# A change to a kernel

A Trainium2 kernel in Tile for eight cores. Each change is traced through the code before it is run; then its result is given, and at the end why.

## The inputs

From the reference program:

~~~python
D_MODEL = 2048
BATCH = 1
SEQ = 256
DEPTH = 1
N_MEM = 256
ATT_HEAD_DIM = 128
ATT_WIDTH = D_MODEL // 2
ATT_HEADS = ATT_WIDTH // ATT_HEAD_DIM
MOBA_BLOCK = 256
MOBA_TOPK = 3
Q_CHUNK = 64
SGU_WIDTH = D_MODEL // 2
SGU_CHUNK = 128
SGU_GROUP_DIM = 128
SGU_GROUPS = SGU_WIDTH // SGU_GROUP_DIM
MEM_HEADS = 4
MEM_WIDTH = D_MODEL // 2
MEM_HEAD_DIM = MEM_WIDTH // MEM_HEADS
N_BRANCH = 3
DN_ALPHA = (2 * DEPTH) ** 0.25
DN_BETA = (8 * DEPTH) ** -0.25
LN_EPS = 1e-5
IN_WIDTHS = (ATT_WIDTH, ATT_WIDTH, ATT_WIDTH, ATT_WIDTH,
             SGU_WIDTH, SGU_WIDTH, SGU_WIDTH,
             MEM_WIDTH, MEM_WIDTH,
             N_BRANCH * D_MODEL)
kernel_name = 'moba_gmlp_memxattn_gated_hybrid'
_first_inputs = setup_float32
_narrow_inputs = setup_float32
~~~

The reference program's inputs, by name, type and shape, before any split over the cores:

~~~text
x: bfloat16 [1, 256, 2048]
mem: bfloat16 [1, 256, 2048]
w_in: bfloat16 [2048, 15360]
w_mem_k: bfloat16 [2048, 1024]
w_mem_v: bfloat16 [2048, 1024]
w_s: bfloat16 [8, 128, 128]
b_s: bfloat16 [8, 128]
ln_v_g: bfloat16 [1024]
ln_v_b: bfloat16 [1024]
w_branch_attn: bfloat16 [1024, 2048]
w_branch_sgu: bfloat16 [1024, 2048]
w_branch_mem: bfloat16 [1024, 2048]
w_out: bfloat16 [2048, 2048]
ln_g: bfloat16 [2048]
ln_b: bfloat16 [2048]
~~~

## The kernel

This version passes the check below.

~~~python
from contextlib import ExitStack
from concourse import mybir
import concourse.bass as bass
from concourse.libnrt import PhysicalAddress, get_dma_mask_from_physical, logical_to_physical_core_id
AF = mybir.ActivationFunctionType
ALU = mybir.AluOpType
AX = mybir.AxisListType
BF = mybir.dt.bfloat16
F32 = mybir.dt.float32
C8 = ("core_a", "core_b", "hbm")
ALPHA = 2.0 ** 0.25
EPS = 1e-5
WBUFS = 8
INFLIGHT = 3
def input_shard_spec():
    return {
        "mem": (None, None, C8),
        "w_mem_k": (None, C8),
        "w_mem_v": (None, C8),
        "w_s": (C8, None, None),
        "b_s": (C8, None),
        "ln_v_g": (C8,),
        "ln_v_b": (C8,),
        "w_branch_attn": (None, C8),
        "w_branch_sgu": (None, C8),
        "w_branch_mem": (None, C8),
        "w_out": (None, C8),
        "ln_g": (C8,),
        "ln_b": (C8,),
    }
def _route(arm, to_rank):
    base = arm.logical - arm.logical % 8
    dst = logical_to_physical_core_id(base + to_rank, arm.node_id_4, trn_type="TRN2")
    return PhysicalAddress.from_phys(dst), get_dma_mask_from_physical(arm.pa.phys, dst)
def _take(mask, n, taken=0):
    picked = [e for e in range(16) if (mask & ~taken) >> e & 1][:n]
    assert len(picked) == n
    return sum(1 << e for e in picked)
def kernel(tc, ins, outs):
    nc = tc.nc
    V, S, G, T = nc.vector, nc.scalar, nc.gpsimd, nc.tensor
    groups = [list(range(8))]
    out = outs[0]
    with (
        tc.sbuf_pool(name="per", bufs=1) as P,
        tc.tile_pool(name="wring", bufs=WBUFS) as WR,
        tc.tile_pool(name="work", bufs=2) as W,
        tc.psum_pool(name="ps", bufs=7) as PS,
        tc.psum_pool(name="pst", bufs=1) as PST,
        ExitStack() as es,
    ):
        def ptile(shape, dt, name):
            return P.tile(shape, dt, name=name)
        memT = ptile([128, 8, 2, 256], BF, "memT")
        Qp = ptile([128, 2, 256], BF, "Qp")
        Kp = ptile([128, 2, 256], BF, "Kp")
        D0 = ptile([128, 2, 2, 128], BF, "D0")
        D1 = ptile([128, 2, 256], BF, "D1")
        D2 = ptile([128, 2, 256], BF, "D2")
        D3 = ptile([128, 2, 256], BF, "D3")
        vst_all = ptile([128, 8, 2, 6], F32, "vst_all")
        Yb = [ptile([128, 8, 256], BF, f"Yall{i}") for i in range(3)]
        Mall = [[ptile([128, 8, 128], BF, f"Mall{i}{c}") for c in range(2)] for i in range(2)]
        zst_all = [ptile([128, 8, 6], F32, f"zst_all{i}") for i in range(2)]
        Fall = [ptile([128, 8, 256], BF, f"Fall{i}") for i in range(2)]
        ident = ptile([128, 128], BF, "ident")
        G.memset(ident[:], 0.0)
        G.affine_select(out=ident[:], in_=ident[:], compare_op=ALU.not_equal, fill=1.0, base=0,
                        pattern=[[-1, 128]], channel_multiplier=1)
        ET = mybir.EngineType
        es.enter_context(tc.manual_schedule(engines={ET.PE, ET.DVE, ET.Activation, ET.Pool, ET.SP}))
        warm = PST.tile([128, 128], BF, name="warm", tag="pst")
        for _ in range(16):
            T.transpose(warm[:], ident[:], ident[:])
        x2 = ins["x"][0]
        w_in = ins["w_in"]
        xn = ptile([128, 2, 2048], BF, "xn")
        loads = []
        def load(dst, src, paced=True, q=nc.sync, ahead=INFLIGHT):
            d = q.dma_start(out=dst, in_=src)
            if paced:
                if len(loads) >= ahead:
                    tc.add_manual_dep(d.ins, loads[-ahead], mybir.DependencyInfo(
                        mybir.DependencyClass.Sync, mybir.DependencyReason.DATA), reason="pace")
                loads.append(d.ins.name)
            return d
        def wtile(name, shape=(128, 8, 256)):
            return WR.tile(list(shape), BF, name=name, tag="w")
        def cols_half(off, hf, name, ahead=INFLIGHT):
            t = wtile(name)
            load(t[:], w_in[hf * 1024:(hf + 1) * 1024, bass.ds(off, 256)].rearrange("(a p) c -> p a c", p=128),
                 ahead=ahead)
            return t
        def load_x(cq):
            load(xn[:, :, cq * 512:(cq + 1) * 512],
                 x2[:, cq * 512:(cq + 1) * 512].rearrange("(t p) d -> p t d", p=128), ahead=5)
        load_x(0)
        load_x(1)
        def unit_off(q, par, hof, even, odd):
            return q.snap(par * ((odd - even) * 1024) + hof + even * 1024)
        apid = nc.scalar.partition_id()
        apar, ahof = nc.scalar.snap(apid % 2), nc.scalar.snap((apid // 2) * 256)
        auo = [unit_off(nc.scalar, apar, ahof, 2, 5), unit_off(nc.scalar, apar, ahof, 0, 1)]
        pid = nc.sync.partition_id()
        par = nc.sync.snap(pid % 2)
        hof = nc.sync.snap((pid // 2) * 256)
        gof = nc.sync.snap(pid * 256)
        suo = [unit_off(nc.sync, par, hof, 2, 5), unit_off(nc.sync, par, hof, 0, 1)]
        wch = []
        def load_chunk(c, q, uo):
            t = wtile(f"wch{c}", (128, 2, 4, 256))
            for u in range(2):
                n = 2 if c == u == 0 else 1
                for i in range(n):
                    w = 4 // n
                    r0 = c * 512 + i * w * 128
                    load(t[:, u, i * w:(i + 1) * w, :],
                         w_in[r0:r0 + w * 128, bass.ds(uo[u], 256)].rearrange("(a p) c -> p a c", p=128), q=q, ahead=6)
            wch.append(t)
        load_chunk(0, nc.scalar, auo)
        load_x(2)
        load_chunk(1, nc.sync, suo)
        load_x(3)
        load_chunk(2, nc.sync, suo)
        load_chunk(3, nc.sync, suo)
        memn = ptile([128, 2, 256], BF, "memn")
        load(memn[:], ins["mem"][0].rearrange("(t p) d -> p t d", p=128), ahead=5)
        uo3, uo2 = unit_off(nc.sync, par, hof, 4, 8), unit_off(nc.sync, par, hof, 3, 6)
        qoff = nc.sync.snap(hof + 7 * 1024)
        qrow = nc.sync.snap(par * 1024)
        wsn = ptile([128, 128], BF, "wsn")
        bsr = ptile([1, 128], BF, "bsr")
        lvg = ptile([128, 128], BF, "lvg")
        lvb = ptile([128, 128], BF, "lvb")
        lg = ptile([128, 256], BF, "lg")
        lb = ptile([128, 256], BF, "lb")
        vpid = nc.vector.partition_id()
        vgof = nc.vector.snap(vpid * 256)
        vpar = nc.vector.snap(vpid % 2)
        vrow = nc.vector.snap(vpar * 8)
        voth = nc.vector.snap(1 - vpar)
        aoth = nc.scalar.snap(1 - apar)
        cmask = ptile([128, 128], F32, "cmask")
        G.memset(cmask[:], 0.0)
        G.affine_select(out=cmask[:], in_=cmask[:], compare_op=ALU.is_ge, fill=-1e30, base=0,
                        pattern=[[-1, 128]], channel_multiplier=1)
        umask = ptile([128, 128], BF, "umask")
        G.memset(umask[:], 1.0)
        G.affine_select(out=umask[:], in_=umask[:], compare_op=ALU.is_ge, fill=0.0, base=0,
                        pattern=[[1, 128]], channel_multiplier=-1)
        onesr = ptile([1, 128], BF, "onesr")
        V.memset(onesr[:], 1.0)
        dia = ptile([128, 2, 128], BF, "dia")
        for i, a2 in enumerate((2.375, 2 * ALPHA - 2.375)):
            V.tensor_scalar(out=dia[:, i, :], in0=ident[:], scalar1=a2, scalar2=None, op0=ALU.mult)
        epst = ptile([128, 1], F32, "epst")
        V.memset(epst[:], EPS)
        with tc.collective(
            replica_groups=groups,
            shared_outs=[memT[:], Qp[:], Kp[:], D0[:], D1[:], D2[:], D3[:], vst_all[:], *[y[:] for y in Yb],
                         *[m[:] for ms in Mall for m in ms], *[z[:] for z in zst_all], *[f[:] for f in Fall]],
            sems=23,
        ) as cc:
            nsem = [0]
            def sem():
                nsem[0] += 1
                return cc.sems[nsem[0] - 1]
            done = sem()
            sent = []
            def bcast(dst, src, pat):
                s = sem()
                inc = cc.remote_dma_broadcast_einops(dst, src, remote_sem=s, repeat=pat, local_sem=done)
                cc.wait_inc(s, inc, acquire=[dst])
                sent.append((nc.gpsimd.remote_dma_broadcast_local_sem_inc, src))
            def transfer(arm, to, mask, s, src, dst):
                pa, _ = _route(arm, to)
                return bass.RemoteDMATransfer(
                    dma_engine_mask=mask, srcs=[src],
                    dsts=[bass.Dst(dst, rid=pa.rid, pnc=pa.pnc, write_sem=s.sem)], alu_op=bass.HOSTGEN_ALU_COPY)
            def pair_send(dst, src_of, dst_of):
                s = sem()
                for arm in tc.SwitchCoreId([ET.Pool], n=128):
                    me = arm.logical % 8
                    mask = _take(_route(arm, me ^ 1)[1], 16)
                    cc.remote_dma_fused([transfer(arm, me ^ 1, mask, s, src_of(me % 2), dst_of(me % 2))], local_sem=done)
                cc.wait_inc(s, 16, acquire=[dst])
                sent.append((16, src_of(0)))
            def exchange(ps, D, name, shape, mine_on_dve):
                st = ptile(shape, BF, name)
                own, oth = (vpar, aoth) if mine_on_dve else (apar, voth)
                e1, e2 = (V.tensor_copy, S.copy) if mine_on_dve else (S.copy, V.tensor_copy)
                e2(out=st[:].unsqueeze(1), in_=ps[:, bass.ds(oth, 1)])
                e1(out=D[:, bass.ds(own, 1)], in_=ps[:, bass.ds(own, 1)])
                pair_send(D[:], lambda p: st[:], lambda p: D[:, p])
            def send_root(t, groups_, lsem, last):
                ss = [sem() for _ in groups_]
                for arm in tc.SwitchCoreId([ET.Pool], n=128):
                    me = arm.logical % 8
                    if me == 0:
                        for s, g in zip(ss, groups_):
                            cc.wait_inc(s, 8 * len(g), acquire=[Fall[t][:, g[0]:g[-1] + 1, :]])
                    else:
                        s = next(s for s, g in zip(ss, groups_) if me in g)
                        m = _take(_route(arm, 0)[1], 8)
                        src = Fall[t][:, 0, :]
                        cc.remote_dma_fused([transfer(arm, 0, m, s, src, Fall[t][:, me, :])], local_sem=lsem)
                        cc.wait_inc(lsem, 8, acquire_for_writing=[src], block_collective=last)
            xT = ptile([128, 16, 256], BF, "xT")
            def tp(cq):
                for hp in range(2):
                    pt = PS.tile([128, 2, 256], BF, name="pt", tag="ps")
                    for a in range(2):
                        for st in range(2):
                            k = cq * 4 + hp * 2 + a
                            T.transpose(pt[:, a, st * 128:(st + 1) * 128], xn[:, st, k * 128:(k + 1) * 128], ident[:])
                    k = cq * 4 + hp * 2
                    (V.tensor_copy if hp == 0 else S.copy)(out=xT[:, k:k + 2, :], in_=pt[:])
            ps0 = PS.tile([128, 2, 256], F32, name="ps0", tag="ps")
            ps1 = PS.tile([128, 2, 256], F32, name="ps1", tag="ps")
            def u0(c):
                for a in range(4 * c, 4 * c + 4):
                    for st in range(2):
                        T.matmul(ps0[:, st, :], lhsT=xT[:, a, st * 128:(st + 1) * 128], rhs=wch[c][:, 0, a % 4, :],
                                 start=(a == 0 and st == 0), stop=(a == 15 and st == 1))
            def u1(c):
                for a in range(4 * c, 4 * c + 4):
                    for ch in range(2):
                        T.matmul(ps1[:, ch, :], lhsT=wch[c][:, 1, a % 4, ch * 128:(ch + 1) * 128], rhs=xT[:, a, :],
                                 start=(a == 0 and ch == 0), stop=(a == 15 and ch == 1))
            tp(0)
            tp(1)
            u0(0)
            u1(0)
            tp(2)
            u0(1)
            u1(1)
            tp(3)
            u0(2)
            u1(2)
            u0(3)
            exchange(ps0[:].rearrange("p s (h c) -> p h s c", h=2), D0, "st0", [128, 2, 128], True)
            u1(3)
            exchange(ps1[:], D1, "st1", [128, 256], False)
            def proj2(ps, ws, hf):
                for a in range(8 * hf, 8 * hf + 8):
                    for ch in range(2):
                        T.matmul(ps[:, ch, :], lhsT=ws[hf][:, a % 8, ch * 128:(ch + 1) * 128], rhs=xT[:, a, :],
                                 start=(a == 0 and ch == 0), stop=(a == 15 and ch == 1))
            w_u3 = [cols_half(uo3, hf, f"wu3{hf}", ahead=4) for hf in range(2)]
            w_u2 = [cols_half(uo2, 0, "wu20")]
            load(wsn[:], ins["w_s"][0], paced=False)
            load(bsr[:], ins["b_s"][:, :], paced=False)
            load(lvg[:], ins["ln_v_g"][:].partition_broadcast(128), paced=False)
            load(lvb[:], ins["ln_v_b"][:].partition_broadcast(128), paced=False)
            w_u2.append(cols_half(uo2, 1, "wu21"))
            ps3 = PS.tile([128, 2, 256], F32, name="ps3", tag="ps")
            proj2(ps3, w_u3, 0)
            mp = PS.tile([128, 2, 256], BF, name="mp", tag="ps")
            mTmine = ptile([128, 2, 256], BF, "mTmine")
            mv_ = memn[:].rearrange("p t (q b) -> p t b q", b=2)
            for b in range(2):
                for t in range(2):
                    T.transpose(mp[:, b, t * 128:(t + 1) * 128], mv_[:, t, b, :], ident[:])
            V.tensor_copy(out=mTmine[:], in_=mp[:])
            xTh = ptile([128, 8, 256], BF, "xTh")
            V.tensor_copy(out=xTh[:], in_=xT[:, bass.ds(vrow, 8), :])
            vg = ptile([128, 2, 128], F32, "vg")
            S.activation(vg[:], D0[:, 1], AF.Gelu_apprx_tanh)
            vst = ptile([128, 2, 6], F32, "vst")
            for st in range(2):
                V.bn_stats(vst[:, st, :], vg[:, st, :])
            bcast(vst_all[:], vst[:], "R p t f -> S p R t f")
            proj2(ps3, w_u3, 1)
            exchange(ps3[:], D3, "st3", [128, 256], True)
            ps2 = PS.tile([128, 2, 256], F32, name="ps2", tag="ps")
            proj2(ps2, w_u2, 0)
            qT, kT, va = D1[:, 0], D1[:, 1], D0[:, 0]
            sc = 128.0 ** -0.5
            s_ps = []
            for i in range(2):
                n = 128 * (i + 1)
                sp = PS.tile([128, n], F32, name=f"s_ps{i}", tag="ps")
                T.matmul(sp[:], lhsT=qT[:, i * 128:(i + 1) * 128], rhs=kT[:, 0:n], start=True, stop=True)
                s_ps.append(sp)
            proj2(ps2, w_u2, 1)
            w_qc = wtile("w_qc")
            load(w_qc[:], w_in[bass.ds(qrow, 1024), bass.ds(qoff, 256)].rearrange("(a p) c -> p a c", p=128))
            ps_q = PS.tile([128, 2, 256], F32, name="ps_q", tag="ps")
            for a in range(8):
                for ch in range(2):
                    T.matmul(ps_q[:, ch, :], lhsT=w_qc[:, a, ch * 128:(ch + 1) * 128], rhs=xTh[:, a, :],
                             start=(a == 0 and ch == 0), stop=(a == 7 and ch == 1))
            exchange(ps2[:], D2, "st2", [128, 256], False)
            bcast(memT[:], mTmine[:], "R p b m -> S p R b m")
            def softmax_rows(src, n, scale, name):
                nm = W.tile([128, 1], F32, name=f"nm_{name}", tag="nm")
                V.tensor_reduce(out=nm[:], in_=src, axis=AX.X, op=ALU.max, negate=True)
                if scale != 1.0:
                    V.tensor_scalar(out=nm[:], in0=nm[:], scalar1=scale, scalar2=None, op0=ALU.mult)
                pe = W.tile([128, n], F32, name=f"pe_{name}", tag="pe")
                sm = W.tile([128, 1], F32, name=f"sm_{name}", tag="sm")
                S.activation(pe[:], src, AF.Exp, bias=nm[:], scale=scale, accum_out=sm[:])
                return pe, sm
            def normalize(pe, sm, n, name):
                rc = W.tile([128, 1], F32, name=f"rc_{name}", tag="rc")
                V.reciprocal(rc[:], sm[:])
                pb = W.tile([128, n], BF, name=f"pb_{name}", tag="pb")
                V.tensor_scalar(out=pb[:], in0=pe[:], scalar1=rc[:], scalar2=None, op0=ALU.mult)
                return pb
            ssb = []
            for i in range(2):
                n = 128 * (i + 1)
                sb = W.tile([128, n], F32, name=f"ssb{i}", tag="ssb")
                if i:
                    V.tensor_scalar(out=sb[:, 0:128], in0=s_ps[i][:, 0:128], scalar1=sc, scalar2=None, op0=ALU.mult)
                V.scalar_tensor_tensor(out=sb[:, n - 128:n], in0=s_ps[i][:, n - 128:n], scalar=sc, in1=cmask[:],
                                       op0=ALU.mult, op1=ALU.add)
                ssb.append(sb)
            ug = ptile([128, 256], F32, "ug")
            S.activation(ug[:], D3[:, 0], AF.Gelu_apprx_tanh)
            stq = ptile([128, 2, 256], BF, "stq")
            V.tensor_copy(out=stq[:], in_=ps_q[:])
            pair_send(Qp[:], lambda p: stq[:], lambda p: Qp[:])
            vmv = ptile([128, 2, 2], F32, "vmv")
            vrs = ptile([128, 2], F32, "vrs")
            vsd = ptile([128, 2], F32, "vsd")
            vln = ptile([128, 2, 128], BF, "vln")
            vtm = ptile([128, 2, 128], F32, "vtm")
            for st in range(2):
                V.bn_aggr(vmv[:, st, :], vst_all[:, :, st, :])
            S.activation(vsd[:], vmv[:, :, 1], AF.Sqrt, bias=epst[:])
            V.reciprocal(vrs[:], vsd[:])
            for st in range(2):
                V.tensor_scalar(out=vtm[:, st, :], in0=vg[:, st, :], scalar1=vmv[:, st, 0:1], scalar2=vrs[:, st:st + 1],
                                op0=ALU.subtract, op1=ALU.mult)
            V.tensor_tensor(out=vtm[:], in0=vtm[:], in1=lvg[:].unsqueeze(1).to_broadcast([128, 2, 128]), op=ALU.mult)
            V.tensor_tensor(out=vln[:], in0=vtm[:], in1=lvb[:].unsqueeze(1).to_broadcast([128, 2, 128]), op=ALU.add)
            ex = [softmax_rows(ssb[i][:], 128 * (i + 1), 1.0, f"a{i}") for i in range(2)]
            pba = [normalize(*ex[i], 128 * (i + 1), f"a{i}") for i in range(2)]
            def silu2(src, name):
                th = W.tile([128, 256], F32, name=f"th_{name}", tag="th")
                S.activation(th[:], src, AF.Tanh, scale=0.5)
                sz = ptile([128, 256], F32, f"sz_{name}")
                V.scalar_tensor_tensor(out=sz[:], in0=th[:], scalar=1.0, in1=src, op0=ALU.add, op1=ALU.mult)
                return sz
            def finish(ysrc, sz, name, slot):
                y = ptile([128, 256], BF, f"y_{name}")
                d = V.scalar_tensor_tensor(out=y[:], in0=ysrc, scalar=0.5, in1=sz[:], op0=ALU.mult, op1=ALU.mult)
                bcast(Yb[slot][:], y[:], "R p m -> S p R m")
                return d.ins.name
            gt = ptile([128, 3, 2, 2, 128], F32, "gt")
            def gate_load(br):
                goff = nc.sync.snap(gof + (9216 + br * 2048))
                return [cols_half(goff, hf, f"wg{br}{hf}") for hf in range(2)]
            def gate_out(br, gp):
                S.activation(gt[:, br].rearrange("p t c k -> p c t k"),
                             gp[:].rearrange("p c (t k) -> p c t k", t=2), AF.Tanh, scale=0.5)
            wg1 = gate_load(1)
            w_kc = wtile("w_kc", (128, 8, 2, 128))
            load(w_kc[:], ins["w_mem_k"].rearrange("(a p b) c -> p a b c", p=128, b=2))
            w_vc = wtile("w_vc", (128, 8, 2, 128))
            load(w_vc[:], ins["w_mem_v"].rearrange("(a p b) c -> p a b c", p=128, b=2))
            gp1 = PS.tile([128, 2, 256], F32, name="gp1", tag="ps")
            proj2(gp1, wg1, 0)
            wtp = PST.tile([128, 128], BF, name="wtp", tag="pst")
            T.transpose(wtp[:], wsn[:], ident[:])
            wsT = ptile([128, 128], BF, "wsT")
            V.tensor_tensor(out=wsT[:], in0=wtp[:], in1=umask[:], op=ALU.mult)
            proj2(gp1, wg1, 1)
            gate_out(1, gp1)
            ps_k = PS.tile([128, 256], F32, name="ps_k", tag="ps")
            for a in range(16):
                T.matmul(ps_k[:], lhsT=w_kc[:, a // 2, a % 2, :], rhs=memT[:, a // 2, a % 2, :],
                         start=(a == 0), stop=(a == 15))
            V.tensor_copy(out=Kp[:, bass.ds(vpar, 1)], in_=ps_k[:].unsqueeze(1))
            pair_send(Kp[:], lambda p: Kp[:, p], lambda p: Kp[:, p])
            Qs = ptile([128, 2, 256], BF, "Qs")
            V.tensor_tensor(out=Qs[:], in0=ps_q[:], in1=Qp[:], op=ALU.add)
            mx_ps = PS.tile([128, 256], F32, name="mx_ps", tag="ps")
            for st in range(2):
                T.matmul(mx_ps[:, st * 128:(st + 1) * 128], lhsT=vln[:, st, :], rhs=wsT[:], start=True, stop=False)
                T.matmul(mx_ps[:, st * 128:(st + 1) * 128], lhsT=onesr[:], rhs=bsr[:], start=False, stop=True)
            PTa = ptile([128, 2, 256], BF, "PTa")
            ptp = PST.tile([128, 2, 256], BF, name="ptp", tag="pst")
            for i in range(2):
                for j in range(i + 1):
                    T.transpose(ptp[:, j, i * 128:(i + 1) * 128], pba[i][:, j * 128:(j + 1) * 128], ident[:])
            V.tensor_copy(out=PTa[:, 0, :], in_=ptp[:, 0, :])
            V.tensor_copy(out=PTa[:, 1, 128:256], in_=ptp[:, 1, 128:256])
            um = ptile([128, 256], F32, "um")
            V.tensor_tensor(out=um[:], in0=mx_ps[:], in1=ug[:], op=ALU.mult)
            sz_g = silu2(D2[:, 1], "g")
            sz_a = silu2(D2[:, 0], "a")
            sz_c = silu2(D3[:, 1], "c")
            finish(um[:], sz_g, "g", 1)
            ps_vc = PS.tile([128, 2, 128], F32, name="ps_vc", tag="ps")
            for mt in range(2):
                for a in range(16):
                    T.matmul(ps_vc[:, mt, :], lhsT=memT[:, a // 2, a % 2, mt * 128:(mt + 1) * 128],
                             rhs=w_vc[:, a // 2, a % 2, :], start=(a == 0), stop=(a == 15))
            vc = ptile([128, 2, 128], BF, "vc")
            V.tensor_copy(out=vc[:], in_=ps_vc[:])
            wg0 = gate_load(0)
            gp0 = PS.tile([128, 2, 256], F32, name="gp0", tag="ps")
            proj2(gp0, wg0, 0)
            ya_ps = PS.tile([128, 256], F32, name="ya_ps", tag="ps")
            T.matmul(ya_ps[:, 0:128], lhsT=va[:, 0, :], rhs=PTa[:, 0, 0:128], start=True, stop=True)
            T.matmul(ya_ps[:, 128:256], lhsT=va[:, 0, :], rhs=PTa[:, 0, 128:256], start=True, stop=False)
            T.matmul(ya_ps[:, 128:256], lhsT=va[:, 1, :], rhs=PTa[:, 1, 128:256], start=False, stop=True)
            finish(ya_ps[:], sz_a, "a", 0)
            l_ps = []
            for i in range(2):
                lp = PS.tile([128, 256], F32, name=f"l_ps{i}", tag="ps")
                for h in range(2):
                    T.matmul(lp[:], lhsT=Qs[:, h, i * 128:(i + 1) * 128], rhs=Kp[:, h, :],
                             start=(h == 0), stop=(h == 1))
                l_ps.append(lp)
            exm = [softmax_rows(l_ps[i][:], 256, 1.0 / 16.0, f"m{i}") for i in range(2)]
            pbm = [normalize(*exm[i], 256, f"m{i}") for i in range(2)]
            proj2(gp0, wg0, 1)
            gate_out(0, gp0)
            wg2 = gate_load(2)
            gp2 = PS.tile([128, 2, 256], F32, name="gp2", tag="ps")
            for a in range(4):
                for ch in range(2):
                    T.matmul(gp2[:, ch, :], lhsT=wg2[0][:, a, ch * 128:(ch + 1) * 128], rhs=xT[:, a, :],
                             start=(a == 0 and ch == 0), stop=False)
            ptm = PST.tile([128, 2, 256], BF, name="ptm", tag="pst")
            PTm = ptile([128, 2, 256], BF, "PTm")
            for i in range(2):
                for j in range(2):
                    T.transpose(ptm[:, j, i * 128:(i + 1) * 128], pbm[i][:, j * 128:(j + 1) * 128], ident[:])
            V.tensor_copy(out=PTm[:], in_=ptm[:])
            for a in range(4, 8):
                for ch in range(2):
                    T.matmul(gp2[:, ch, :], lhsT=wg2[0][:, a, ch * 128:(ch + 1) * 128], rhs=xT[:, a, :],
                             start=False, stop=False)
            yc_ps = PS.tile([128, 256], F32, name="yc_ps", tag="ps")
            for j in range(2):
                T.matmul(yc_ps[:], lhsT=vc[:, j, :], rhs=PTm[:, j, :], start=(j == 0), stop=(j == 1))
            yc_done = finish(yc_ps[:], sz_c, "c", 2)
            proj2(gp2, wg2, 1)
            gate_out(2, gp2)
            w_b = [None] * 3
            for br, n in ((1, "w_branch_sgu"), (0, "w_branch_attn"), (2, "w_branch_mem")):
                t = wtile(f"w_b{br}")
                load(t[:], ins[n].rearrange("(a p) c -> p a c", p=128))
                w_b[br] = t
            w_o = []
            for hf in range(2):
                t = wtile(f"w_o{hf}")
                d = load(t[:], ins["w_out"][hf * 1024:(hf + 1) * 1024, :].rearrange("(a p) c -> p a c", p=128))
                if hf == 0:
                    tc.add_manual_dep(d.ins, yc_done, mybir.DependencyInfo(
                        mybir.DependencyClass.Sync, mybir.DependencyReason.DATA), reason="y_c first")
                w_o.append(t)
            load(lg[:], ins["ln_g"][:].partition_broadcast(128), paced=False)
            load(lb[:], ins["ln_b"][:].partition_broadcast(128), paced=False)
            xr = ptile([128, 2, 256], BF, "xr")
            V.tensor_copy(out=xr[:], in_=xn[:, :, bass.ds(vgof, 256)])
            lgh = ptile([128, 256], F32, "lgh")
            def branch(t, ct):
                acc = None
                for br in (1, 0, 2):
                    bp = PS.tile([128, 128], F32, name=f"bp{br}{t}{ct}", tag="ps")
                    for h in range(8):
                        T.matmul(bp[:], lhsT=w_b[br][:, h, ct * 128:(ct + 1) * 128],
                                 rhs=Yb[br][:, h, t * 128:(t + 1) * 128], start=(h == 0), stop=(h == 7))
                    tm = ptile([128, 128], F32, f"mt{br}{t}{ct}")
                    V.scalar_tensor_tensor(out=tm[:], in0=gt[:, br, t, ct], scalar=1.0, in1=bp[:],
                                           op0=ALU.add, op1=ALU.mult)
                    if acc is None:
                        acc = tm
                    else:
                        dst = ptile([128, 128], BF if br == 2 else F32, f"ma{br}{t}{ct}")
                        V.tensor_tensor(out=dst[:], in0=acc[:], in1=tm[:], op=ALU.add)
                        acc = dst
                bcast(Mall[t][ct][:], acc[:], "R p m -> S p R m")
            for t in range(2):
                for ct in range(2):
                    branch(t, ct)
            o3 = out[0].rearrange("(t p) (r c) -> t p r c", p=128, c=256)
            zst = [ptile([128, 6], F32, f"zst{t}") for t in range(2)]
            z = []
            def outproj(t):
                op = PS.tile([128, 256], F32, name=f"op{t}", tag="ps")
                for i in range(2):
                    T.matmul(op[:], lhsT=dia[:, i, :], rhs=xr[:, t, :], start=(i == 0), stop=False)
                for ct in range(2):
                    for r in range(8):
                        T.matmul(op[:], lhsT=Mall[t][ct][:, r, :], rhs=w_o[r // 4][:, (r * 2 + ct) % 8, :],
                                 start=False, stop=(r == 7 and ct == 1))
                z.append(op)
            zmv = [ptile([128, 2], F32, f"zmv{t}") for t in range(2)]
            zsd = [ptile([128, 1], F32, f"zsd{t}") for t in range(2)]
            zrs = [ptile([128, 1], F32, f"zrs{t}") for t in range(2)]
            zw = [ptile([128, 256], F32, f"zw{t}") for t in range(2)]
            def stats(t):
                V.bn_stats(zst[t][:], z[t][:])
                bcast(zst_all[t][:], zst[t][:], "R p f -> S p R f")
            def center(t):
                V.bn_aggr(zmv[t][:], zst_all[t][:])
                S.activation(zsd[t][:], zmv[t][:, 1:2], AF.Sqrt, bias=epst[:], scale=0.25)
                V.scalar_tensor_tensor(out=zw[t][:], in0=z[t][:], scalar=zmv[t][:, 0:1], in1=lgh[:],
                                       op0=ALU.subtract, op1=ALU.mult)
                V.reciprocal(zrs[t][:], zsd[t][:])
            lsem = sem()
            def final(t):
                fin = Fall[t][:, 0, :]
                V.scalar_tensor_tensor(out=fin, in0=zw[t][:], scalar=zrs[t][:], in1=lb[:], op0=ALU.mult, op1=ALU.add)
            V.tensor_scalar(out=lgh[:], in0=lg[:], scalar1=0.5, scalar2=None, op0=ALU.mult)
            outproj(0)
            stats(0)
            outproj(1)
            center(0)
            stats(1)
            final(0)
            send_root(0, [range(1, 8)], lsem, False)
            center(1)
            final(1)
            cc.wait_inc(done, sum(n for n, _ in sent), acquire_for_writing=[a for _, a in sent], block_collective=True)
            send_root(1, [range(1, 4), range(4, 8)], lsem, True)
            with tc.If(pid == 0):
                nc.sync.dma_start(out=o3[0], in_=Fall[0][:])
                for h in range(2):
                    nc.sync.dma_start(out=o3[1][:, h * 4:(h + 1) * 4, :], in_=Fall[1][:, h * 4:(h + 1) * 4, :])
~~~

## The check

Each version is built for the chip and then run in the instruction-level simulator with its race detector on. The run must end, and the outputs must be finite and agree with the reference within bounds. A version can fail by a data race, a semaphore race, a deadlock, NaN or inf, wrong values, a read of memory that it has not written, or a refusal by the build. The simulator fills memory that was never written with NaN and refuses most reads of bytes that still belong to an earlier tile. Tile gives a tile its slot at its first write; tiles of one tag take their slots in the order in which the code first writes them, while other ready work may be reordered; a deadlock over slots is found when the kernel is built.

## Change 1, to the kernel above

~~~diff
--- before.py
+++ after.py
@@ -84,6 +84,9 @@
                         mybir.DependencyClass.Sync, mybir.DependencyReason.DATA), reason="pace")
                 loads.append(d.ins.name)
             return d
+        def after(d, name):
+            tc.add_manual_dep(d.ins, name, mybir.DependencyInfo(
+                mybir.DependencyClass.Sync, mybir.DependencyReason.DATA), reason="exchange first")
         def wtile(name, shape=(128, 8, 256)):
             return WR.tile(list(shape), BF, name=name, tag="w")
         def cols_half(off, hf, name, ahead=INFLIGHT):
@@ -91,11 +94,10 @@
             load(t[:], w_in[hf * 1024:(hf + 1) * 1024, bass.ds(off, 256)].rearrange("(a p) c -> p a c", p=128),
                  ahead=ahead)
             return t
-        def load_x(cq):
-            load(xn[:, :, cq * 512:(cq + 1) * 512],
-                 x2[:, cq * 512:(cq + 1) * 512].rearrange("(t p) d -> p t d", p=128), ahead=5)
-        load_x(0)
-        load_x(1)
+        def load_x(c0, c1):
+            load(xn[:, :, c0:c1], x2[:, c0:c1].rearrange("(t p) d -> p t d", p=128), ahead=6)
+        load_x(0, 512)
+        load_x(512, 768)
         def unit_off(q, par, hof, even, odd):
             return q.snap(par * ((odd - even) * 1024) + hof + even * 1024)
         apid = nc.scalar.partition_id()
@@ -118,9 +120,10 @@
                          w_in[r0:r0 + w * 128, bass.ds(uo[u], 256)].rearrange("(a p) c -> p a c", p=128), q=q, ahead=6)
             wch.append(t)
         load_chunk(0, nc.scalar, auo)
-        load_x(2)
+        load_x(768, 1024)
+        load_x(1024, 1536)
         load_chunk(1, nc.sync, suo)
-        load_x(3)
+        load_x(1536, 2048)
         load_chunk(2, nc.sync, suo)
         load_chunk(3, nc.sync, suo)
         memn = ptile([128, 2, 256], BF, "memn")
@@ -150,16 +153,13 @@
                         pattern=[[1, 128]], channel_multiplier=-1)
         onesr = ptile([1, 128], BF, "onesr")
         V.memset(onesr[:], 1.0)
-        dia = ptile([128, 2, 128], BF, "dia")
-        for i, a2 in enumerate((2.375, 2 * ALPHA - 2.375)):
-            V.tensor_scalar(out=dia[:, i, :], in0=ident[:], scalar1=a2, scalar2=None, op0=ALU.mult)
         epst = ptile([128, 1], F32, "epst")
         V.memset(epst[:], EPS)
         with tc.collective(
             replica_groups=groups,
             shared_outs=[memT[:], Qp[:], Kp[:], D0[:], D1[:], D2[:], D3[:], vst_all[:], *[y[:] for y in Yb],
                          *[m[:] for ms in Mall for m in ms], *[z[:] for z in zst_all], *[f[:] for f in Fall]],
-            sems=23,
+            sems=25,
         ) as cc:
             nsem = [0]
             def sem():
@@ -190,21 +190,27 @@
                 own, oth = (vpar, aoth) if mine_on_dve else (apar, voth)
                 e1, e2 = (V.tensor_copy, S.copy) if mine_on_dve else (S.copy, V.tensor_copy)
                 e2(out=st[:].unsqueeze(1), in_=ps[:, bass.ds(oth, 1)])
-                e1(out=D[:, bass.ds(own, 1)], in_=ps[:, bass.ds(own, 1)])
+                i = e1(out=D[:, bass.ds(own, 1)], in_=ps[:, bass.ds(own, 1)])
                 pair_send(D[:], lambda p: st[:], lambda p: D[:, p])
-            def send_root(t, groups_, lsem, last):
-                ss = [sem() for _ in groups_]
+                return i.ins.name
+            to_root = {}
+            def send_root(t, pieces, lsem, last):
+                ss = [sem() for _ in pieces]
                 for arm in tc.SwitchCoreId([ET.Pool], n=128):
                     me = arm.logical % 8
                     if me == 0:
-                        for s, g in zip(ss, groups_):
-                            cc.wait_inc(s, 8 * len(g), acquire=[Fall[t][:, g[0]:g[-1] + 1, :]])
+                        for s, (g, k) in zip(ss, pieces):
+                            cc.wait_inc(s, 8 * len(g), acquire=[Fall[t][k, g[0]:g[-1] + 1, :]])
                     else:
-                        s = next(s for s, g in zip(ss, groups_) if me in g)
                         m = _take(_route(arm, 0)[1], 8)
-                        src = Fall[t][:, 0, :]
-                        cc.remote_dma_fused([transfer(arm, 0, m, s, src, Fall[t][:, me, :])], local_sem=lsem)
-                        cc.wait_inc(lsem, 8, acquire_for_writing=[src], block_collective=last)
+                        for s, (g, k) in zip(ss, pieces):
+                            if me in g:
+                                cc.remote_dma_fused([transfer(arm, 0, m, s, Fall[t][k, 0, :], Fall[t][k, me, :])],
+                                                    local_sem=lsem)
+                                to_root[arm.logical] = to_root.get(arm.logical, 0) + 8
+                        if last:
+                            cc.wait_inc(lsem, to_root[arm.logical], acquire_for_writing=[f[:, 0, :] for f in Fall],
+                                        block_collective=True)
             xT = ptile([128, 16, 256], BF, "xT")
             def tp(cq):
                 for hp in range(2):
@@ -290,7 +296,7 @@
                 for ch in range(2):
                     T.matmul(ps_q[:, ch, :], lhsT=w_qc[:, a, ch * 128:(ch + 1) * 128], rhs=xTh[:, a, :],
                              start=(a == 0 and ch == 0), stop=(a == 7 and ch == 1))
-            exchange(ps2[:], D2, "st2", [128, 256], False)
+            u2_done = exchange(ps2[:], D2, "st2", [128, 256], False)
             bcast(memT[:], mTmine[:], "R p b m -> S p R b m")
             def softmax_rows(src, n, scale, name):
                 nm = W.tile([128, 1], F32, name=f"nm_{name}", tag="nm")
@@ -345,7 +351,7 @@
                 return sz
             def finish(ysrc, sz, name, slot):
                 y = ptile([128, 256], BF, f"y_{name}")
-                d = V.scalar_tensor_tensor(out=y[:], in0=ysrc, scalar=0.5, in1=sz[:], op0=ALU.mult, op1=ALU.mult)
+                d = V.scalar_tensor_tensor(out=y[:], in0=ysrc, scalar=0.25 / ALPHA, in1=sz[:], op0=ALU.mult, op1=ALU.mult)
                 bcast(Yb[slot][:], y[:], "R p m -> S p R m")
                 return d.ins.name
             gt = ptile([128, 3, 2, 2, 128], F32, "gt")
@@ -359,7 +365,7 @@
             w_kc = wtile("w_kc", (128, 8, 2, 128))
             load(w_kc[:], ins["w_mem_k"].rearrange("(a p b) c -> p a b c", p=128, b=2))
             w_vc = wtile("w_vc", (128, 8, 2, 128))
-            load(w_vc[:], ins["w_mem_v"].rearrange("(a p b) c -> p a b c", p=128, b=2))
+            after(load(w_vc[:], ins["w_mem_v"].rearrange("(a p b) c -> p a b c", p=128, b=2)), u2_done)
             gp1 = PS.tile([128, 2, 256], F32, name="gp1", tag="ps")
             proj2(gp1, wg1, 0)
             wtp = PST.tile([128, 128], BF, name="wtp", tag="pst")
@@ -451,8 +457,7 @@
                 t = wtile(f"w_o{hf}")
                 d = load(t[:], ins["w_out"][hf * 1024:(hf + 1) * 1024, :].rearrange("(a p) c -> p a c", p=128))
                 if hf == 0:
-                    tc.add_manual_dep(d.ins, yc_done, mybir.DependencyInfo(
-                        mybir.DependencyClass.Sync, mybir.DependencyReason.DATA), reason="y_c first")
+                    after(d, yc_done)
                 w_o.append(t)
             load(lg[:], ins["ln_g"][:].partition_broadcast(128), paced=False)
             load(lb[:], ins["ln_b"][:].partition_broadcast(128), paced=False)
@@ -484,8 +489,7 @@
             z = []
             def outproj(t):
                 op = PS.tile([128, 256], F32, name=f"op{t}", tag="ps")
-                for i in range(2):
-                    T.matmul(op[:], lhsT=dia[:, i, :], rhs=xr[:, t, :], start=(i == 0), stop=False)
+                T.matmul(op[:], lhsT=ident[:], rhs=xr[:, t, :], start=True, stop=False)
                 for ct in range(2):
                     for r in range(8):
                         T.matmul(op[:], lhsT=Mall[t][ct][:, r, :], rhs=w_o[r // 4][:, (r * 2 + ct) % 8, :],
@@ -500,7 +504,7 @@
                 bcast(zst_all[t][:], zst[t][:], "R p f -> S p R f")
             def center(t):
                 V.bn_aggr(zmv[t][:], zst_all[t][:])
-                S.activation(zsd[t][:], zmv[t][:, 1:2], AF.Sqrt, bias=epst[:], scale=0.25)
+                S.activation(zsd[t][:], zmv[t][:, 1:2], AF.Sqrt, bias=epst[:], scale=ALPHA * ALPHA)
                 V.scalar_tensor_tensor(out=zw[t][:], in0=z[t][:], scalar=zmv[t][:, 0:1], in1=lgh[:],
                                        op0=ALU.subtract, op1=ALU.mult)
                 V.reciprocal(zrs[t][:], zsd[t][:])
@@ -508,19 +512,21 @@
             def final(t):
                 fin = Fall[t][:, 0, :]
                 V.scalar_tensor_tensor(out=fin, in0=zw[t][:], scalar=zrs[t][:], in1=lb[:], op0=ALU.mult, op1=ALU.add)
-            V.tensor_scalar(out=lgh[:], in0=lg[:], scalar1=0.5, scalar2=None, op0=ALU.mult)
+            V.tensor_scalar(out=lgh[:], in0=lg[:], scalar1=ALPHA, scalar2=None, op0=ALU.mult)
+            near, far, tok = range(1, 4), range(4, 8), slice(0, 128)
             outproj(0)
             stats(0)
             outproj(1)
             center(0)
+            final(0)
+            send_root(0, [(near, tok), (far, tok)], lsem, False)
             stats(1)
-            final(0)
-            send_root(0, [range(1, 8)], lsem, False)
             center(1)
             final(1)
             cc.wait_inc(done, sum(n for n, _ in sent), acquire_for_writing=[a for _, a in sent], block_collective=True)
-            send_root(1, [range(1, 4), range(4, 8)], lsem, True)
+            send_root(1, [(near, tok), (far, slice(0, 64)), (far, slice(64, 128))], lsem, True)
             with tc.If(pid == 0):
-                nc.sync.dma_start(out=o3[0], in_=Fall[0][:])
-                for h in range(2):
-                    nc.sync.dma_start(out=o3[1][:, h * 4:(h + 1) * 4, :], in_=Fall[1][:, h * 4:(h + 1) * 4, :])
+                for t in range(2):
+                    nc.sync.dma_start(out=o3[t][:, 0:4, :], in_=Fall[t][:, 0:4, :])
+                    for k in [tok] if t == 0 else [slice(0, 64), slice(64, 128)]:
+                        nc.sync.dma_start(out=o3[t][k, 4:8, :], in_=Fall[t][k, 4:8, :])
~~~

### Trace

1. Hunks in order.
 - A helper `after(d, name)` adds a Sync edge.
 - `load_x` takes column bounds. Five x loads replace four, with `ahead=6`, into `xn`.
 - `dia` and its two DVE writes go.
 - `sems=23` becomes 25.
 - `exchange` returns the name of its `e1` instruction.
 - `send_root` takes (ranks, partition slice) pieces. The t=0 wait on `lsem` goes, and the last wait takes a total from `to_root`.
 - `u2_done` names the copy into D2, and the `w_vc` load (ring tag "w") waits for it.
 - The scale in `finish` becomes `0.25 / ALPHA`.
 - The `w_o` edge is written through `after`.
 - `outproj` uses `ident` once.
 - The Sqrt scale and `lgh` change.
 - `final(0)` and `send_root(0, …)` move ahead of `stats(1)`.
 - The final output DMAs become five.

2. Do the x loads cover `xn`? The bounds are 0–512, 512–768, 768–1024, 1024–1536 and 1536–2048, which is all 2048 columns with no overlap. `tp(1)` reads blocks k=4..7, columns 512–1023, so it depends on two loads. `tp(2)` reads 1024–1535. Every byte has a writer earlier in the program.

3. Can pacing make a cycle?
 - The indices are: x 0–512 is 0, x 512–768 is 1, and chunk 0 gives 2, 3, 4 (u=0 has n=2, u=1 has n=1). Then x 768–1024 is 5, x 1024–1536 is 6, chunk 1 is 7 and 8, and x 1536–2048 is 9.
 - Load 5 finds `len(loads)` at 5, below 6, so it gets no edge. Load 6 waits for load 0, load 7 for 1, load 8 for 2, load 9 for 3.
 - Loads 2–4 on the ACT queue carry no edge, so SP's load 8 waits on something that already runs free. `memn` comes after chunks 2 and 3 and reaches back five. Every edge points backwards.

4. The `dia` removal. Its only reader was `outproj`, now `lhsT=ident[:]`, written by Pool before the collective. The two removed DVE instructions had no other reader. `ident` is bf16 SBUF, 128 by 128, and `xr[:, t, :]` is bf16, so the operands are legal. The first matmul has `start=True`, which sets the bits of the 256 columns. The 16 that follow have `start=False`, and the last has r=7, ct=1 with stop. That is one group in one 1 KiB region of one bank.

5. Are the values still right?
 - Before: `sz` is 2·silu, so y with 0.5 is exact. `tm` holds (tanh+1)·bp, twice the gated branch. The `dia` sum is 2·ALPHA, so `op` was 2z. Variance times 0.25 and `lgh` 0.5 undo it.
 - Now y carries 1/(2·ALPHA) more. All three branches go through `finish`, and everything from there to `op` is linear, so `op` = x + 2·out/(2·ALPHA) = z/ALPHA.
 - The variance is var/ALPHA², and `scale=ALPHA * ALPHA` returns var, with EPS added after scaling. `lgh` is ALPHA·lg, and ALPHA·(z−mean)/ALPHA is right. `lb` is added unscaled in `final`. The three constants agree, and 1.0 is exact in bf16 where 2.375 needed a correction term.

6. Is 25 enough semaphores?
 - Old count: `done` 1, four exchanges 4, `vst` and `memT` 2, `Qp` and `Kp` 2, three `finish` 3, four `branch` 4, two `stats` 2, `lsem` 1, `send_root` 1+2. That is 22 of 23, so the old code had one spare.
 - New: `send_root` takes 2+3, giving 24 of 25. The highest index used is 23.

7. `exchange` now reads `i.ins.name`. For D0 and D3, `i` is a `V.tensor_copy`; for D1 and D2 it is an `S.copy`. The printed code already uses `.ins` on results of `dma_start` and `scalar_tensor_tensor`. That `S.copy` returns such an object as well is not printed, and this stays a small risk.

8. Can the edge on `w_vc` deadlock?
 - The SP queue holds, in order, the `w_u3`, `w_u2`, `w_qc`, `wg1` and `w_kc` loads, then `w_vc`. The awaited ACT copy needs `ps2`, hence `w_u2` and `xT`, all issued before on SP.
 - Earlier on ACT are the D0, D1 and D3 copies and the Gelu on `D0[:, 1]`, which needs the partner's D0 send. The partner's send needs its own x loads and early chunks, and no load behind `w_vc`.
 - PE before the end of `proj2(ps2, w_u2, 1)` reads chunks, `memn`, `w_u3`, `w_u2`, and D0/D1 views for `s_ps`. None needs a load behind `w_vc`.
 - Ring: `w_vc` is tile 12 of eight slots, so it takes the slot of tile 4, `wu30`, freed by `proj2(ps3, w_u3, 0)`, which is earlier still. No path leads back.

9. The increments at the root.
 - For t=0, near is 1–3 with 3·8=24 and far is 4–7 with 4·8=32. For t=1, near waits 24 and each far half has its own semaphore and waits 32.
 - Each sender uses a mask of eight engines, and each transfer carries the `s` of its piece. Every wait needs the full sum of its piece, so no partial count passes, the danger that the Trainium skill's DMA page states for shared semaphores.

10. The `lsem` totals. Rank 1 sends one t=0 transfer (8) and one at t=1 (8), total 16, waited once. Rank 5 sends 8, then 8+8, total 24. `to_root` is keyed by `arm.logical`, each arm's body is traced once per call, and the key exists for every non-root arm by the last call. Transfers from both calls share `lsem`, but the only wait asks for all of them, so different increments cannot meet it early. The root arm neither increments nor waits on it, as before.

11. Does dropping the t=0 wait leave the source exposed? `Fall[0][:, 0, :]` is written once, by `final(0)`, and on non-root ranks by nothing later. The last wait names `f[:, 0, :]` for both tensors, which covers both 64-partition halves. Source and destination slices name the same partitions, through dim 0.

12. Can moving `send_root(0, …)` before `stats(1)` hang? On rank 0, Pool waits for seven `final(0)` transfers before it broadcasts `zst[1]`. A rank's `final(0)` needs `zst_all[0]` from all ranks, and rank 0 sent that in `stats(0)`, earlier on Pool. DVE order is now bn_stats(0), `center(0)`, `final(0)`, bn_stats(1), so no `final(0)` needs t=1 data. Senders do not wait in the t=0 call. `lb` and `lgh` come from loads that precede this point. After rank 0's wait, its `stats(1)` proceeds and all ranks get `zst_all[1]`. The `done` total still includes both `stats` sends, both before it.

13. The tail. `[tok] if t == 0 else […]` parses as one iterable. Slots 0–3 include rank 0's own DVE write and the near acquire. Slots 4–7 are read by the same partition slices that were acquired: one DMA for t=0 and two for t=1. The five DMAs cover all 2·128·8·256 elements once.

14. Forecast. No fault followed from the printed lines. The riskiest new access is the pair of half-partition remote writes into `Fall[1]`; `cc.wait_inc(s, 8 * len(g), acquire=[Fall[t][k, …]])`, with one semaphore per half, closes it. The single `lsem` total is next and matches 16 or 24. What remains is builder handling of differing waits per arm and of the name returned by `S.copy`. The version is expected to pass.

Verdict before the run: it passes the check (chance of passing: 88 in 100).

### Result

The version passed the check.

## Why change 1 passed

A near version deadlocked:

~~~text
concourse.bass_interp.DeadlockException: Deadlock detected!
 Core 6 deadlocked waiting for Sem97 (barrier_Pool_Activation_PE_DVE_SP_release), sem=0 is_ge 1 in instruction I-4897
 Core 6 deadlocked waiting for Sem117 (collective_16_88), sem=24 is_ge 384 in instruction I-6112
~~~

From that version to this one:

~~~diff
--- before.py
+++ after.py
@@ -208,7 +208,7 @@
                                 cc.remote_dma_fused([transfer(arm, 0, m, s, Fall[t][k, 0, :], Fall[t][k, me, :])],
                                                     local_sem=lsem)
-                                to_root[me] = to_root.get(me, 0) + 8
+                                to_root[arm.logical] = to_root.get(arm.logical, 0) + 8
                         if last:
-                            cc.wait_inc(lsem, to_root[me], acquire_for_writing=[f[:, 0, :] for f in Fall],
+                            cc.wait_inc(lsem, to_root[arm.logical], acquire_for_writing=[f[:, 0, :] for f in Fall],
                                         block_collective=True)
             xT = ptile([128, 16, 256], BF, "xT")
~~~

The place most easily broken is the count that closes the root sends. `tc.SwitchCoreId([ET.Pool], n=128)` traces 128 arms, and `me = arm.logical % 8` gives 16 arms each rank. One core runs one arm, so a running total must be kept per arm. `to_root[arm.logical]` does that: ranks 1–3 reach 8+8 = 16, ranks 4–7 reach 8+16 = 24. Those are the counts their own transfers raise on `lsem`. Arms may announce different totals; after the join the largest, 24, is the target and the join pads the others.

The near version kept `to_root[me]`, shared by 16 arms. For rank 6 the total grows to 16·24 = 384, which is the message's `is_ge 384`, while `sem=24` is exactly what core 6 really sent. With arms traced in ascending order, arm 6 alone would ask for 128+16 = 144; 384 is the total of whichever arm of rank 6 was traced last. Whether core 6 ran that arm or met its total at the join is not shown: the tracing order and the instruction behind I-6112 are not printed. The barrier wait on Sem97 likely follows from that stall.

The rule, that a count waited on a `local_sem` must equal what the running core adds, comes from the code and the message.

On a chip. No chip run of this version is shown, and a pass in the simulator leaves that open.

The trace in hindsight. The forecast was right. Step 10 decided it: "`to_root` is keyed by `arm.logical`" and the totals 16 and 24 recount correctly, though it never says that a key on `me` would mix 16 arms.

Step 12 is false in "Pool waits for seven `final(0)` transfers before it broadcasts `zst[1]`" and "After rank 0's wait". Rank 0's `cc.wait_inc` without `block_collective=True` only declares a count and holds no engine; the later accesses to the acquired `Fall[0]` slices, the output DMAs, wait. The absence of a hang holds all the more.

Step 8 is also wrong in "D0/D1 views for `s_ps`": `s_ps` reads only `qT` and `kT`, both views of D1. Its conclusion does not change.

Step 10's "traced once per call" rested on unprinted builder code; the pass fits it. The result also settles step 7's doubt about the name from `S.copy`, and step 14's about differing waits per arm.

To carry over. When a Python dictionary accumulates a `local_sem` total while `SwitchCoreId` arms are traced, check that its key is unique per arm, and that the total equals what the one core running that arm adds.
